# A change to a kernel

A Trainium2 kernel in raw Bass. Each change is traced through the code before it is run; then its result is given, and at the end why.

## The inputs

From the reference program:

~~~python
D_MODEL = 1024
BATCH = 1
SEQ = 1024
DEPTH = 1
CTX_LEN = 256
GRID_W = 64
GLA_HEADS = 4
GLA_DK = 128
GLA_DV = 256
GLA_KW = GLA_HEADS * GLA_DK
GLA_VW = GLA_HEADS * GLA_DV
GATE_RANK = 16
GATE_NORM = 16.0
CHUNK = 64
ROPE_BASE = 10000.0
POOL_WINDOWS = (2, 4, 8, 16)
POOL_GROUPS = 4
POOL_W = D_MODEL
POOL_GW = POOL_W // POOL_GROUPS
EPS = 1e-6
IN_SPLITS = (GLA_KW, GLA_KW, GLA_VW, GLA_VW, GATE_RANK, GATE_RANK, POOL_W, POOL_W, D_MODEL, D_MODEL)
D_IN = 2 * GLA_KW + 2 * GLA_VW + 2 * GATE_RANK + 2 * POOL_W + 2 * D_MODEL
HEAD_DIM = 64
N_HEADS = D_MODEL // HEAD_DIM
N_FOX_HEADS = N_HEADS // 2
N_SB_HEADS = N_HEADS - N_FOX_HEADS
FOX_WIDTH = N_FOX_HEADS * HEAD_DIM
SB_WIDTH = N_SB_HEADS * HEAD_DIM
MIX_WIDTH = FOX_WIDTH + SB_WIDTH
IN_COLS = 3 * FOX_WIDTH + N_FOX_HEADS + 3 * SB_WIDTH
D_FF = ((8 * D_MODEL // 3 + 127) // 128) * 128
CONV_WIDTH = 3
BLOCK_Q = 128
_drawn_inputs = setup_inputs
def setup_inputs(seed=0):
    out = dict(first_inputs(seed))
    for name, value in second_inputs(seed + 1).items():
        if name != "x":
            out[name + "_2"] = value
    return out
def setup_inputs(seed=0):
    import zlib
    import numpy as np
    out = dict(_drawn_inputs(seed))
    spreads = {}
    factors = {'b_mod': 3.776, 'conv_b_2': 5.013}
    for name, (base, spread) in spreads.items():
        noise = np.random.default_rng([zlib.crc32(name.encode()), seed]).standard_normal(out[name].shape)
        drawn = base * np.exp(spread * noise) if base else spread * noise
        out[name] = __import__('jax').numpy.asarray(drawn.astype(out[name].dtype))
    for name, factor in factors.items():
        out[name] = (out[name] * factor).astype(out[name].dtype)
    return out
~~~

## The kernel

This version passes the check below. Parts that the changes do not touch are left out, as marked.

~~~python
import numpy as np
import concourse.bass as bass
from concourse import mybir
F32 = mybir.dt.float32
F32R = mybir.dt.float32r
BF16 = mybir.dt.bfloat16
U8 = mybir.dt.uint8
U16 = mybir.dt.uint16
ALU = mybir.AluOpType
ACT = mybir.ActivationFunctionType
AX = mybir.AxisListType
P = 128
D = 1024
KT = D // P
T = 1024
TT = T // P
TC = 256
NB = 512
EPS = 1e-6
HEADS, DK, DV = 4, 128, 256
RANK = 16
GATE_NORM = 16.0
GRID_W = 64
CH = 128
# ... lines 25 to 56 left out
PRE_JOBS = pre_jobs()
J_LR = len(PRE_JOBS)
J_GLA = J_LR + 1
GLA_JOBS = 10
# ... lines 61 to 71 left out
        self.known, self.at, self.n, self.loop, self.sems = known, {}, {}, {}, {}
# ... lines 73 to 76 left out
    def mark(self, engine, name, ins, turn=None):
        ins.then_inc(self.sems[engine], 1)
        self.n[engine] += 1
        key = (engine, name) if turn is None else (engine, name, turn)
        assert key not in self.at, key
        self.at[key] = (self.n[engine], self.loop.get(engine))
        return ins
    def value(self, engine, name, turn=None):
# ... lines 85 to 88 left out
        if (engine, name) not in table:
# ... lines 90 to 94 left out
        before, per = self.known.get(loop, (0, 1))
        return before + (n - before) + turn * per
    def wait(self, eng, engine, name, turn=None):
        if type(turn) is int and turn < 0:
            return
        eng.wait_ge(self.sems[engine], self.value(engine, name, turn))
    def wait_last(self, eng, engine, names, turn=None):
        self.wait(eng, engine, max(names, key=lambda name: self.value(engine, name, 0)), turn)
# ... lines 103 to 107 left out
        self.before = self.n[engine]
# ... lines 109 to 111 left out
        self.at[self.loop[engine]] = (self.before, per)
# ... lines 113 to 115 left out
def program(nc, a, out, known):
    base = (nc.sbuf_base + 511) // 512 * 512
    KB = 1024
# ... lines 119 to 121 left out
    H = [sb("H_hi", 0, [P, KT, T], F32R), sb("H_lo", 32 * KB, [P, KT, T], F32R)]
# ... lines 123 to 129 left out
    ones = sb("ones", C0 + 1664, [P, P])
# ... lines 131 to 144 left out
    G = [nc.alloc_psum_tensor(f"G{s}", [P, 2 * NB], F32)[:, :] for s in range(2)]
# ... lines 146 to 156 left out
    w_hi_made, w_ready, gemm_done = sem("w_hi_made"), sem("w_ready"), sem("gemm_done")
    S = Steps(known)
    S.start(nc, ("pe", "act", "dve", "pool"))
    engines = {"pe": nc.tensor, "act": nc.scalar, "dve": nc.vector, "pool": nc.gpsimd}
    def passes(slot, mov, tiles, dst, n_cols=T, late=None):
        return products((w_hi[:, slot], w_lo[:, slot]), mov, tiles, dst, n_cols, late)
    def products(weights, mov, tiles, dst, n_cols, late=None):
        (whi, wlo), (hi, lo) = weights, mov
# ... lines 165 to 174 left out
    def gemm(j, slot, mov, freed=None, n_cols=T, kt=KT, pair=None, late=None):
        pe = nc.tensor
        pe.wait_ge(w_ready, j + 1)
        if freed:
            S.wait(pe, *freed)
        passes(slot, mov, range(kt), G[slot] if pair is None else pair, n_cols, late).then_inc(gemm_done, 1)
    def load_w(j, slot, src, kt=KT, first=False):
        if not first:
            nc.sync.wait_ge(w_ready, j - 1)
        nc.sync.dma_start(w_raw[:, slot, 0:kt, :], src).then_inc(w_landed[slot], 16)
    def split_hi(eng, j, slot, landed, kt=KT, first=False):
        eng.wait_ge(w_landed[slot], 16 * (landed - J_GLA // 2))
        if not first:
            eng.wait_ge(gemm_done, j - 1)
# ... lines 189 to 192 left out
    def split_lo(j, slot, kt=KT):
        nc.gpsimd.wait_ge(w_hi_made, j + 1 - J_GLA)
        nc.gpsimd.tensor_tensor(w_lo[:, slot, 0:kt, :], w_raw[:, slot, 0:kt, :],
                                w_hi[:, slot, 0:kt, :].bitcast(F32), ALU.subtract).then_inc(w_ready, 1)
# ... lines 197 to 213 left out
    def take(name, shape, dt=F32, size=None):
        nonlocal o
        n = int(np.prod(shape[1:])) * {F32: 4, F32R: 4, BF16: 2, U8: 1}[dt]
        step = 512 if n >= 4096 else 32
        at = o = (o + step - 1) // step * step
        o = (o + n + 31) // 32 * 32
        assert o <= END, (name, o, END)
        return sb(name, at, shape, dt)
# ... lines 222 to 256 left out
    c_S = sb("c_S", F_at, [P, HEADS, 2, DV])
# ... lines 258 to 271 left out
    pre_w = [(w_hi[:, s, :, :], w_lo[:, s, :, :]) for s in range(2)] + [(w_third[0], w_third[1])]
    pre_w.append((sb("w_fourth_hi", fourth_at, [P, KT, P], F32R), sb("w_fourth_lo", fourth_at + 4 * KB, [P, KT, P], F32R)))
    pre_raw = [sb(f"pre_raw{s}", at, [P, KT, P]) for s, at in enumerate((80 * KB, 84 * KB, 68 * KB, fourth_at + 4 * KB))]
    SLOTS = len(pre_w)
    ALL_PRE = PRE_JOBS + [("lr", 0)]
    BIG = [j for j, (kind, n) in enumerate(PRE_JOBS) if kind in "uz"]
    def pre_src(kind, n):
# ... lines 279 to 282 left out
        if kind == "lr" or n == 0:
            return w_in[W_LR], KT
        at = GLA_JOBS * (n - 1) if n < 5 else GLA_JOBS * ((n - 5) // 2) + 2 + (n - 5) % 2
        return w_in[W_HEAD + at], KT
    def pre_reader(kind, n):
        return "dve" if kind == "p" else "act", (kind, "job", n)
    def pre_load(j):
        src, kt = pre_src(*ALL_PRE[j])
        if j >= SLOTS:
            nc.sync.wait_ge(gemm_done, j - SLOTS + 1)
        nc.sync.dma_start(pre_raw[j % SLOTS][:, 0:kt, :], src).then_inc(pre_landed[j % SLOTS], 16)
    HI_ON_ACT = [j for j, (kind, n) in enumerate(PRE_JOBS) if j >= 3 and (kind == "ctx" or j == CTX_FIRST)]
    def pre_hi(eng, j):
        kt = pre_src(*ALL_PRE[j])[1]
        hi, raw = pre_w[j % SLOTS][0][:, 0:kt, :], pre_raw[j % SLOTS][:, 0:kt, :]
        eng.wait_ge(pre_landed[j % SLOTS], 16 * (j // SLOTS + 1))
        if eng is nc.scalar:
            S.mark("act", ("hi", "w", j), eng.activation(hi, raw, ACT.Copy))
# ... lines 301 to 306 stand in the diff
        nc.gpsimd.tensor_tensor(lo, raw, hi.bitcast(F32), ALU.subtract).then_inc(w_ready, 1)
    def pre_split(j):
        if j not in HI_ON_ACT:
            pre_hi(nc.gpsimd, j)
        pre_lo(j)
    def pre_gemm(j):
        pe, (kind, n) = nc.tensor, ALL_PRE[j]
        pe.wait_ge(w_ready, j + 1)
        if kind == "p":
            S.wait(pe, "dve", ("pooled lo", n // 2, 1))
        if j >= 2:
            S.wait(pe, *pre_reader(*ALL_PRE[j - 2]))
        mov = hc if kind == "ctx" else d_mov if kind == "p" else H
        products(pre_w[j % SLOTS], mov, range(pre_src(kind, n)[1]), G[j % 2], TC if kind == "ctx" else T).then_inc(gemm_done, 1)
    def broadcast(ap, n):
        return ap.to_broadcast([ap.shape[0], ap.shape[1], n])
    def chunks(v, n=8):
        return v.rearrange("p (c t) -> p c t", c=n)
    def chunk_mask(dst, name):
        g = nc.gpsimd
        S.mark("pool", f"{name} ones", g.memset(dst, 1.0))
        S.wait(g, "pool", f"{name} ones")
        S.mark("pool", name, g.memset(chunks(dst)[:, :, 0:1], 0.0))
    HALF = KT // 2
    def turned_into(q):
        return U[0] if q == 5 else G[1][:, NB:2 * NB]
    with nc.Block() as block:
        @block.sync
        def _(sp):
# ... lines 336 to 360 left out
            S.wait(sp, "pool", "gate weights cleared")
            sp.dma_start(wup[0:RANK, 0, :], a["w_gate_up_f"]).then_inc(cpar_landed, 16)
            sp.dma_start(wup[RANK:2 * RANK, 1, :], a["w_gate_up_b"]).then_inc(cpar_landed, 16)
# ... lines 364 to 375 left out
        def _(g):
# ... lines 377 to 379 left out
            S.wait(g, "pool", "ones made")
            for j in range(3):
                pre_split(j)
            S.wait(g, "dve", ("ctx low", 1))
# ... lines 384 to 391 left out
        def _(pe):
# ... lines 393 to 410 left out
            for q in (1, 2, 3):
# ... lines 412 to 415 left out
                if q == 2:
                    S.wait(pe, "pool", "ones made")
# ... lines 418 to 421 left out
            def ctx_product(j, ks):
                pe.wait_ge(w_ready, j + 1)
                whi, wlo = pre_w[j % SLOTS]
# ... lines 425 to 428 left out
            S.wait(pe, "dve", ("ctx low", 0))
# ... lines 430 to 442 left out
            S.wait(pe, "dve", ("ctx low", 1))
            for j in range(2):
                ctx_product(j, range(HALF, KT)).then_inc(gemm_done, 1)
# ... lines 446 to 448 left out
            def ctx_gates(d):
# ... lines 450 to 452 left out
                for hh in range(2):
                    S.wait(pe, *(("act", ("ctx gates", 0, hh)) if d else ("act", ("modulation rows", 5))))
# ... lines 455 to 460 left out
            def turn_values(i):
                S.wait(pe, "act", ("ctx", "job", 6 + 2 * i))
                S.wait(pe, *(("act", ("ctx gates", 1, i)) if i < 2 else ("dve", ("vc", i - 2))))
# ... lines 464 to 474 left out
            def updates(d):
                for h in range(HEADS):
# ... lines 477 to 484 left out
            for j in range(3, J_LR):
                if j == CTX_FIRST:
                    turn_modulation(5)
                    pe.wait_ge(w_ready, j + 1)
                    S.wait(pe, *pre_reader(*ALL_PRE[j - 2]))
                    whi, wlo = pre_w[j % SLOTS]
                    for k in range(KT):
                        S.wait(pe, "dve", ("scaled", k))
                        for w, mov in ((whi, H[0]), (whi, H[1]), (wlo, H[0])):
                            for n in range(2):
                                cols = slice(n * NB, (n + 1) * NB)
                                mm = pe.matmul(G[j % 2][:, cols], w[:, k, :], mov[:, k, cols], start=k == 0 and w is whi and mov is H[0], stop=k == KT - 1 and w is wlo)
                    mm.then_inc(gemm_done, 1)
                else:
                    pre_gemm(j)
                b = BIG.index(j) if j in BIG else None
                if b in (0, 1):
                    ctx_gates(b)
                elif b in (4, 6, 8, 10):
                    turn_values((b - 4) // 2)
                elif b in (11, 12):
                    turn_keys(b - 11)
# ... lines 507 to 513 stand in the diff
            act.wait_ge(par_landed, 16)
            S.wait(act, "pool", "silu place cleared")
            S.mark("act", "silu made", act.activation(silp[:, :, 0:2], par[:, 0:16].rearrange("p (c k) -> p k c", k=KT), ACT.Silu))
            def square(k):
                act.wait_ge(x_landed[k], 16)
                if k in (1, 2):
                    S.wait(act, "dve", "ctx squares added")
# ... lines 521 to 523 left out
            def ctx_high(h):
                S.wait(act, "dve", ("ctx normed", h))
                ks = slice(h * HALF, (h + 1) * HALF)
                S.mark("act", ("ctx high", h), act.activation(hc[0][:, ks, :], cT[:, ks, :], ACT.Copy))
            def modulation_rows(q):
# ... lines 529 to 531 left out
                S.mark("act", ("modulation rows", q), act.activation(mrow[q % 2], U[q % 2], ACT.Copy))
# ... lines 533 to 553 left out
            S.mark("act", "x root", act.activation(rstd, G[0][:, NB:NB + TT], ACT.Sqrt, scale=1.0 / D, bias=epsc))
            modulation_rows(4)
            def evac(j):
                kind, n = ALL_PRE[j]
                act.wait_ge(gemm_done, j + 1)
                src = G[j % 2]
                if kind == "ctx":
                    src = src[:, 0:TC]
                    if n == 0:
                        src, dst = src[0:2 * RANK], lrc[0:2 * RANK]
                        S.wait(act, "pool", "ctx low rank cleared")
# ... lines 565 to 597 left out
            def gates_with_bias(d):
                for hh in range(2):
                    S.wait(act, "pe", ("ctx gates", d, hh))
                    for h in range(2):
                        head = 2 * hh + h
# ... lines 603 to 605 left out
            def gate_logs():
                S.wait(act, "act", ("ctx gates", 1, 1))
# ... lines 608 to 610 left out
                S.wait(act, "act", "ctx gates abs")
# ... lines 612 to 614 left out
                S.wait(act, "act", "ctx gates exp")
# ... lines 616 to 649 left out
        def _(v):
# ... lines 651 to 671 left out
            def ctx_low(h):
                ks = slice(h * HALF, (h + 1) * HALF)
                S.wait(v, "act", ("ctx high", h))
# ... lines 675 to 701 left out
            def norm_step(k, second):
# ... lines 703 to 706 left out
                else:
                    S.wait(v, "act", ("hi", k))
# ... lines 709 to 719 left out
            def decay_sums():
                S.wait(v, "pool", "chunk mask")
                for d in range(2):
                    S.wait(v, "act", ("ctx gate logs", d))
# ... lines 724 to 739 left out
            def states(d):
                if d == 0:
                    S.wait(v, "act", "ctx totals")
                for h in range(HEADS):
# ... lines 744 to 748 left out
                    S.mark("dve", ("ctx state", d, h), v.scalar_tensor_tensor(
                        c_S[:, h, d, :], c_S[:, h, d, :], c_t[:, d, 2 * h + near:2 * h + near + 1], u[:, near * DV:(near + 1) * DV], ALU.mult, ALU.add))
            def pool_windows(t):
# ... lines 752 to 754 left out
                do(("pool sums", t), v.tensor_tensor_scan(cs[:, PAD + 1:], u_in, u_in, 0.0, ALU.add, ALU.bypass))
                do(("pool windows", t), v.tensor_tensor(w, cs[:, PAD + half:PAD + half + T], cs[:, PAD - half:PAD - half + T], ALU.subtract))
                v.wait_ge(inv_landed, 16 * (g + 1))
                do(("pool means", t), v.tensor_tensor(w, w, inv, ALU.mult))
                do(("pooled", t), v.tensor_tensor(w, w, u_in[:, 0:T], ALU.subtract))
            def pooled_parts(g):
                for m in range(2):
                    do(("pooled hi", g, m), v.tensor_copy(d_mov[0][:, m, :], pw[:, m, :]))
                    do(("pooled lo", g, m), v.tensor_tensor(d_mov[1][:, m, :], pw[:, m, :], d_mov[0][:, m, :].bitcast(F32), ALU.subtract))
# ... lines 764 to 766 left out
            for j in range(3, J_LR):
# ... lines 768 to 772 left out
                elif kind == "p":
                    v.wait_ge(gemm_done, j + 1)
# ... lines 775 to 786 left out
                        do(("ctx keys", d), v.tensor_tensor(c_k[d], kc, c_l[d], ALU.mult))
                if b in (5, 7, 9, 11):
                    copy_values((b - 5) // 2)
                elif b in (14, 15):
                    states(b - 14)
            v.wait_ge(const_landed, 48)
            barrier("dve", 2)
# ... lines 794 to 801 stand in the diff
        vT = take("vT", [P, T])
        V = take("V", [P, TT, DV])
        E = [take("exps0", [P, T]), take("exps1", [P, T])]
        X = [take(f"scaled{i}", [P, T]) for i in range(4)]
        probs = take("scores", [P, TT, CH])
        gz = take("silu_zA", [P, 2, T])
        ST = [take("states_f", [P, TT, DV]), take("states_b", [P, TT, DV])]
# ... lines 809 to 811 left out
        tab_landed, wup_landed, s_landed, swapped = sem("tables_landed"), sem("wup_landed"), sem("states_landed"), sem("swap_landed")
        gate_stored, a_stored = sem("gates_stored"), sem("a_stored")
        PAIRS = len(LEVELS) + 2
        o_T = X[2:4]
        b_landed = [sem(f'b_landed{k}') for k in range(KT)]
        o_sq = [t.rearrange("p c t -> p (c t)") for t in KN]
        def gla_job(h, i):
            return J_GLA + GLA_JOBS * h + i
# ... lines 820 to 827 left out
        def _(sp):
            def load_job(j):
                load_w(j, j % 2, slab(w_in, W_HEAD + j - J_GLA))
            sp.wait_ge(gemm_done, J_LR - 2)
            load_job(J_GLA)
            load_job(J_GLA + 1)
            after_phase(sp, 2)
            sp.dma_start(cos, a["cos"]).then_inc(tab_landed, 16)
# ... lines 836 to 844 stand in the diff
                    if h or i > 1:
                        load_job(gla_job(h, i))
                    if i == 5:
                        if h:
                            S.wait(sp, "pe", "o 3", h - 1)
                        for d in range(2):
                            sp.dma_start(ST[d][:, 7 * d, :], s0_d[h, d]).then_inc(s_landed, 16)
                        if h + 1 < HEADS:
                            load_gates(h + 1)
        @block.gpsimd
        def _(g):
            def split_job(j):
# ... lines 857 to 867 stand in the diff
            def turn_to(h, dst_free, name, src, blocks):
                nonlocal turns
                s = turns % 2
                turns += 1
                S.wait(pe, *dst_free)
                for i, b in enumerate(blocks):
# ... lines 874 to 886 stand in the diff
            def level(h, w):
                S.wait(pe, "dve", f"stage {w}", h)
                if w != 2:
                    S.wait(pe, "dve", f"placed {max(w - 2, 0)}", h)
                kx, qx = X[2 * (w % 2)], X[2 * (w % 2) + 1]
                for c in range(TT):
                    mm = pe.matmul(level_bank(w)[:, c * CH:(c + 1) * CH], kx[:, c * CH:(c + 1) * CH], qx[:, c * CH:(c + 1) * CH], start=True, stop=True)
                S.mark("pe", f"level {w}", mm, h)
            def last_job(n):
                j = gla_job(HEADS - 1, 9)
                if n == 0:
                    pe.wait_ge(w_ready, j + 1)
                    S.wait(pe, "act", "gate evac 1", HEADS - 1)
                cols = slice(n * NB, (n + 1) * NB)
                for k in range(KT):
                    for w, m in ((w_hi, H[0]), (w_hi, H[1]), (w_lo, H[0])):
                        mm = pe.matmul(G[1][:, cols], w[:, j % 2, k, :], m[:, k, cols], start=k == 0 and w is w_hi and m is H[0], stop=k == KT - 1 and w is w_lo)
# ... lines 904 to 906 left out
            def o_summed(h):
                S.wait(pe, "dve", "o squares", h)
                for n in range(2):
                    S.wait(pe, "act", f"o {2 + n}", h)
                    mm = pe.matmul(U[n], ones, o_sq[0][:, n * NB:(n + 1) * NB], start=True, stop=True)
                    S.mark("pe", f"o summed {n}", mm, h)
            job(0, 0)
            gates(0, 0)
            job(0, 1)
            gates(0, 1)
            for h in range(HEADS):
# ... lines 918 to 920 left out
                for n in range(2):
                    turn_to(h, ("act", f"summed r{n}", h - 1) if h else ("act", f"gates f{n}", 0), f"v turned 0{n}", vT, range(4 * n, 4 * n + 4))
# ... lines 923 to 927 left out
                for d in range(2):
                    for n in range(2):
                        turn_to(h, ("act", f"V 1{n}" if d == 0 else f"KN 0{n}", h), f"keys turned {d}{n}", X[d], range(4 * n, 4 * n + 4))
# ... lines 931 to 944 left out
                S.wait(pe, "act", f"gates b1", h)
# ... lines 946 to 957 left out
                more = h + 1 < HEADS
                if more:
                    job(h, 9)
                    gates(h + 1, 0)
                    level(h, 7)
                    job(h + 1, 0)
                    gates(h + 1, 1)
                else:
                    last_job(0)
                    level(h, 7)
                    last_job(1).then_inc(gemm_done, 1)
                S.wait(pe, "dve", "placed 7", h)
                S.wait(pe, "dve", f"stage {PAIRS - 1}", h)
                for m in range(2):
                    for n in range(2):
                        i = 2 * m + n
                        S.wait(pe, *(("act", f"o {i - 2}", h) if i >= 2 else ("act", f"gates f{n}", h + 1) if more else ("dve", "placed 6", h)))
                        for c in range(4 * n, 4 * n + 4):
                            dst = U[n][:, (c % 4) * CH:(c % 4 + 1) * CH]
                            cols, f = slice(c * CH, (c + 1) * CH), slice(m * P, (m + 1) * P)
                            pe.matmul(dst, V[:, c, f], probs[:, c, :], start=True, stop=False)
                            pe.matmul(dst, ST[0][:, c, f], X[0][:, cols], start=False, stop=False)
                            mm = pe.matmul(dst, ST[1][:, c, f], X[1][:, cols], start=False, stop=True)
# ... lines 981 to 984 left out
            pe.wait_ge(w_ready, J_BRB + 1)
            S.wait(pe, "act", "gate evac 2", HEADS - 1)
            for k in range(KT):
                S.wait(pe, "dve", ("b lo", k))
                for w, mov in ((w_hi, H[0]), (w_hi, H[1]), (w_lo, H[0])):
                    for n in range(2):
                        cols = slice(n * NB, (n + 1) * NB)
                        mm = pe.matmul(G[0][:, cols], w[:, 0, k, :], mov[:, k, cols], start=k == 0 and w is w_hi and mov is H[0], stop=k == KT - 1 and w is w_lo)
            mm.then_inc(gemm_done, 1)
            o_summed(HEADS - 1)
            S.mark("pe", "phase 3 ended", pe.drain())
# ... lines 996 to 1003 stand in the diff
            def swap():
                for q in range(4):
                    src = q ^ 1
                    act.dma_start(sw[32 * q:32 * q + 32, :], raw[32 * src:32 * src + 32, :]).then_inc(swapped, 16)
            def raw_k(h):
                act.wait_ge(gate_stored, 64 * h)
                evac(h, 0, "raw k", raw)
                S.wait(act, "act", "raw k", h)
                swap()
            def gates(h, d):
                b = col("bgb" if d else "bgf", h)
                S.wait(act, "act", f"exps {PAIRS - 1} {d}", h - 1)
                for n in range(2):
                    S.wait(act, "pe", f"gates {'fb'[d]}{n}", h)
                    S.mark("act", f"gates {'fb'[d]}{n}", act.activation(L[d][:, d + n * NB:d + (n + 1) * NB], S2[:, n * NB:(n + 1) * NB] if d else U[n], ACT.Identity, bias=b), h)
            def gates_abs(h):
                S.wait(act, "act", "gates b1", h)
# ... lines 1021 to 1023 left out
                S.mark("act", "gates abs", i, h)
            def gates_exp(h):
                S.wait(act, "act", "gates abs", h)
                for d in range(2):
                    i = act.activation(E[d], E[d], ACT.Exp, scale=-1.0)
                S.mark("act", "gates exp", i, h)
            def gates_ln(h):
                S.wait(act, "act", "gates exp", h)
                for d in range(2):
                    S.mark("act", f"gate logs {d}", act.activation(E[d], E[d], ACT.Ln, bias=1.0), h)
# ... lines 1034 to 1041 left out
            def o_copy(h, i):
                m, n = i // 2, i % 2
                S.wait(act, "pe", f"o {i}", h)
                S.mark("act", f"o {i}", act.activation(o_T[m][:, n * NB:(n + 1) * NB], U[n], ACT.Copy), h)
# ... lines 1046 to 1053 left out
            def gate(h, i):
# ... lines 1055 to 1060 left out
                S.wait(act, "act", f"gate evac {i}", h)
# ... lines 1062 to 1072 left out
            for h in range(HEADS):
                S.wait(act, "dve", "rope k", h)
                evac(h, 1, "raw q", raw, scale=float(DK) ** -0.5)
                S.wait(act, "act", "raw q", h)
# ... lines 1077 to 1131 left out
            act.wait_ge(gate_stored, 64 * HEADS)
            act.wait_ge(a_stored, 32 * HEADS)
            barrier("act", 3)
        @block.vector
        def _(v):
            def me(name, h):
                S.wait(v, "dve", name, h)
            def rope(h, name, n, dst):
                S.wait(v, "act", f"raw {name}", h)
# ... lines 1141 to 1148 left out
            def logs(h):
                for d in range(2):
                    S.wait(v, "act", f"gate logs {d}", h)
                    S.mark("dve", f"logs {d}", v.scalar_tensor_tensor(L[d][:, d:d + T], L[d][:, d:d + T], 0.0, E[d], ALU.min, ALU.subtract), h)
            def sums(h):
# ... lines 1154 to 1162 left out
                S.mark("dve", "ends f", v.tensor_copy(te[:, 0, :].unsqueeze(2), chunks(L[0][:, 0:T])[:, :, CH - 1:CH]), h)
                S.mark("dve", "ends b", v.tensor_tensor(te[:, 1, :].unsqueeze(2), te[:, 1, :].unsqueeze(2), chunks(L[1][:, 0:T])[:, :, CH - 1:CH], ALU.add), h)
                S.mark("dve", "exponents 0", v.tensor_tensor(chunks(E[0]), broadcast(chunks(F)[:, :, CH - 1:CH], CH), chunks(F), ALU.subtract), h)
            F, B = L[0][:, 0:T], L[1][:, 0:T]
            def stage(h, w, first, second):
# ... lines 1168 to 1171 left out
                for e, src in enumerate((first, second)):
                    S.wait(v, "act", f"exps {w} {e}", h)
                    i = v.tensor_tensor(X[2 * (w % 2) + e], src, E[e], ALU.mult)
                    S.mark("dve", f"stage {w}" if e else f"stage {w} k", i, h)
            def exponents(h, w):
# ... lines 1177 to 1183 left out
                v.tensor_tensor(kl, fb, fl, ALU.subtract)
                S.mark("dve", f"exponents {w} 0", v.tensor_tensor(kr, br, bb, ALU.subtract), h)
                me(f"stage {w - 1}", h)
                v.tensor_tensor(ql, bb, bl, ALU.subtract)
                S.mark("dve", f"exponents {w} 1", v.tensor_tensor(qr, fr, fb, ALU.subtract), h)
            def place(h, w):
                S.wait(v, "pe", f"level {w}", h)
                s2 = chunks(level_bank(w))
                if w == 0:
                    S.mark("dve", "placed 0", v.scalar_tensor_tensor(probs, s2, 2.0, ident.unsqueeze(1).to_broadcast([P, TT, P]), ALU.mult, ALU.mult), h)
                else:
                    me(f"placed {w - 1}", h)
                    S.mark("dve", f"placed {w}", v.copy_predicated(probs, lvl[:, w - 1, :].unsqueeze(1).to_broadcast([P, TT, P]), s2), h)
            def o_squares(h):
                S.wait(v, "act", "o squares 1", h)
                S.mark("dve", "o squares", v.tensor_tensor(o_sq[0], o_sq[0], o_sq[1], ALU.add), h)
            def o_scaled(h):
                S.wait(v, "act", "summed r1", h)
                S.mark("dve", "o rstd", v.reciprocal(o_sq[1], o_sq[1]), h)
                me("o rstd", h)
                for m in range(2):
                    S.mark("dve", f"o normed {m}", v.scalar_tensor_tensor(o_T[m], o_T[m], col("gg", m), o_sq[1], ALU.mult, ALU.mult), h)
                for m in range(2):
                    me(f"o normed {m}", h)
# ... lines 1208 to 1213 stand in the diff
            rope_k(0)
            logs(0)
            sums(0)
            for h in range(HEADS):
                if h:
                    o_scaled(h - 1)
# ... lines 1220 to 1225 left out
                for d in range(2):
                    for i in range(4):
                        S.wait(v, "pe", f"updates {d}{i}", h)
                        for n in range(2):
# ... lines 1230 to 1235 left out
                            S.mark("dve", f"state {d}{i}" if n or i == 3 else f"state {d}{i} 0",
                                   v.scalar_tensor_tensor(ST[d][:, to, :], ST[d][:, c, :], tx[:, d, c:c + 1], U[i % 2][:, n * DV:(n + 1) * DV], ALU.mult, ALU.add), h)
# ... lines 1238 to 1247 left out
                S.mark("dve", f"exponents {PAIRS - 1} 1", v.tensor_tensor(chunks(E[1]), broadcast(te[:, 1, :].unsqueeze(2), CH), chunks(B), ALU.subtract), h)
                place(h, len(LEVELS))
                stage(h, PAIRS - 1, Q, Q)
                if h + 1 < HEADS:
                    rope_k(h + 1)
                    logs(h + 1)
                else:
                    for k in range(KT):
                        S.wait(v, "act", ("b hi", k))
                        S.mark("dve", ("b lo", k), v.tensor_tensor(H[1][:, k, :], H[1][:, k, :].bitcast(F32), H[0][:, k, :].bitcast(F32), ALU.subtract))
# ... lines 1258 to 1284 left out
        def low_parts(j0, first, pairs, kt=KT):
# ... lines 1286 to 1288 left out
        def products_of_8(name, j0, mov, kt=KT, late=None, freed=None):
# ... lines 1290 to 1298 left out
        def residual_act(name, first_wait, fetch=None, squares=True):
# ... lines 1300 to 1303 left out
            with act.Fori(0, KT // 2) as i:
                for m in range(2):
# ... lines 1306 to 1308 left out
                    if squares:
                        S.wait(act, "dve", f"{name} sum {m}", i - 1)
# ... lines 1311 to 1314 left out
        def residual_dve(name, j0, fetched=None, gate=False, squares=True):
# ... lines 1316 to 1320 left out
            with v.Fori(0, KT // 2) as i:
                for m in range(2):
                    v.wait_ge(gemm_done, j0 + 2 * i + m + 1)
# ... lines 1324 to 1329 left out
                    if squares:
                        S.wait(v, "act", f"{name} square {m}", i)
                        S.mark("dve", f"{name} sum {m}", v.tensor_tensor(S2, S2, bs[:, m, :], ALU.add))
                        S.wait(v, "dve", f"{name} sum {m}", i)
# ... lines 1334 to 1337 left out
        def _(sp):
            load_pair(J_BRB, a["w_branch_b"], 0)
            S.wait(sp, "pe", "x used")
            for k in range(KT):
                if k == HALF:
                    sp.wait_ge(gemm_done, J_BRB)
                sp.dma_start(H[1][:, k, :].bitcast(F32), b_d[k]).then_inc(b_landed[k], 16)
# ... lines 1345 to 1352 left out
        def _(pe):
            freed = {1: ("act", "gate evac 3", HEADS - 1), 2: ("dve", "placed 7", HEADS - 1), 3: ("act", "summed r1", HEADS - 1)}
# ... lines 1355 to 1389 left out
        def _(v):
# ... lines 1391 to 1395 left out
            for k in range(KT):
                v.wait_ge(gemm_done, J_BRB + k + 1)
                v.wait_ge(gs_landed[k % 2], 16 * (k // 2) + 16)
                S.mark("dve", "brb job", v.tensor_tensor(X2[:, k, :], BANKS[k % 4], gs[:, k % 2, :], ALU.mult), k)
                S.wait(v, "act", "a hi", k)
# ... lines 1401 to 1403 left out
            with v.Fori(0, KT // 2) as i:
                for m in range(2):
                    k = 2 * i + m
                    v.wait_ge(gemm_done, J_BRA + k + 1)
# ... lines 1408 to 1412 left out
                    S.wait(v, "act", f"mix hi {m}", i)
# ... lines 1414 to 1417 left out
            for k in range(KT):
                v.wait_ge(gemm_done, J_OUT + k + 1)
# ... lines 1420 to 1426 left out
                S.wait(v, "act", "out hi", k)
# ... lines 1428 to 1466 left out
        X = "sf"
# ... lines 1468 to 1517 left out
        def _(sp):
# ... lines 1519 to 1522 left out
            sp.wait_ge(gemm_done, J_OUT2)
# ... lines 1524 to 1531 left out
        def _(g):
            for j in (J_FL, J_ATT, J_ATT + 1):
                split(j, j % 2, j // 2 + 1)
            for j in range(J_ATT + 2, J_OUT2 + 2):
                S.wait(g, "act", "w high", j)
                g.tensor_tensor(w_lo[:, j % 2], w_raw[:, j % 2], w_hi[:, j % 2].bitcast(F32), ALU.subtract).then_inc(w_ready, 1)
# ... lines 1538 to 1540 left out
        def _(pe):
            FL_FIRST = 5
            pe.wait_ge(w_ready, J_FL + 1)
# ... lines 1544 to 1562 left out
            forget_logits(range(FL_FIRST, KT)).then_inc(gemm_done, 1)
# ... lines 1564 to 1566 left out
            def piece(q, p):
                h, part = divmod(p, 3)
                j, half = J_ATT + 3 * q + h // 2, h % 2
                bank = FIRST_BANKS[h] if q == 0 else J
                if part == 0:
                    if half == 0:
                        pe.wait_ge(w_ready, j + 1)
                    if q == 0 and h == 2:
                        S.wait(pe, "dve", "f projected")
                    elif q or h > 3:
                        S.wait(pe, "dve", "evac", 6 * q + h - (2 if q == 0 else 1))
                cols = slice(half * NB, half * NB + NB)
# ... lines 1579 to 1583 left out
                elif part == 2:
                    mm.then_inc(gemm_done, 1)
            def scores(g):
# ... lines 1587 to 1591 left out
                elif tile_of(g - 2)[0] == "f":
                    S.wait(pe, "dve", "first", g - 2)
                else:
                    S.wait(pe, "act", "taken", g - 2)
                if g % TILES == 0:
                    S.wait(pe, "act", "k high", r)
                    S.wait(pe, "dve", "k low", r)
                t = slice(tt * P, (tt + 1) * P)
                for b in range((w + NB - 1) // NB):
                    cols = slice(b * NB, min(w, (b + 1) * NB))
# ... lines 1602 to 1612 left out
            def values(g):
# ... lines 1614 to 1616 left out
                if g == 0:
                    S.wait(pe, "dve", "evac", 5)
# ... lines 1619 to 1627 left out
            def v_turned(r):
                for half in range(2):
                    S.wait(pe, "dve", "evac", 6 * r + 4 + half)
# ... lines 1631 to 1666 left out
            def early(k):
                pe.wait_ge(w_ready, J_OUT2 + k + 1)
                if k == 0:
                    for t in EARLY_TILES:
                        S.wait(pe, "dve", "heads lo", t)
                    S.wait(pe, "dve", "first", STEPS - 1)
# ... lines 1673 to 1690 left out
            late(0, [LATE], False, True).then_inc(gemm_done, 1)
# ... lines 1692 to 1694 left out
            for k in range(1, KT):
                early(k)
                S.wait(pe, "dve", "out2 late", k - 1)
                late(k, range(HEADS), True, True).then_inc(gemm_done, 1)
        @block.scalar
        def _(act):
# ... lines 1701 to 1719 left out
            def w_high(j):
                act.wait_ge(w_landed[j % 2], 16 * (j // 2 + 1 - J_GLA // 2))
                act.wait_ge(gemm_done, j - 1)
                S.mark("act", "w high", act.activation(w_hi[:, j % 2], w_raw[:, j % 2], ACT.Copy), j)
            def q_high(q, hh):
                Qh = SETS[q % 2][0]
                if hh == 0:
                    S.wait(act, "dve", "evac", 6 * q + 1)
# ... lines 1728 to 1730 left out
            def k_high(q):
                Ks = SETS[q % 2][2]
                S.wait(act, "dve", "evac", 6 * q + 3)
# ... lines 1734 to 1747 left out
            def not_taken(g):
                w = (g % TT + 1) * P
                S.wait(act, "pe", "z", g)
                S.wait(act, "dve", "first", g - 2)
# ... lines 1752 to 1756 left out
            def probs(g):
                p = pr[g % 2][:, 0:(g % TT + 1) * P]
                S.wait(act, "dve", "first", g)
# ... lines 1760 to 1776 left out
            for s in range(-TILES - SHIFT, STEPS + 1):
# ... lines 1778 to 1802 left out
                if 0 <= s < STEPS:
                    if X[r % 2] == "s" and m == 4:
                        if r == 0:
                            act.wait_ge(nf_stored, 16)
                        S.wait(act, "dve", "first", s - m - TT - 1)
                        act.dma_start(fsum[0], nf_d[r:r + 1, :].to_broadcast([P, T])).then_inc(nf_landed[0], 16)
                    if X[r % 2] == "f" and m == 1:
                        S.wait(act, "dve", "first", s - m - 1)
                        act.dma_start(fsum[1], nf_d[r:r + 1, :].to_broadcast([P, T])).then_inc(nf_landed[1], 16)
# ... lines 1812 to 1833 left out
            for k in range(KT):
                S.wait(act, "dve", "out2 job", k)
                S.wait(act, "dve", "out2 sum", k - 1)
# ... lines 1837 to 1839 left out
        def _(v):
# ... lines 1841 to 1862 left out
            v.wait_ge(gemm_done, J_FL + 1)
# ... lines 1864 to 1871 left out
            def evac(q, h):
# ... lines 1873 to 1875 left out
                elif m == 1:
                    S.wait(v, "act", "q high 1", q)
                    me("q low", q)
                else:
                    S.wait(v, "act", "k high", q)
# ... lines 1881 to 1883 left out
                else:
                    v.wait_ge(gemm_done, J_ATT + 3 * q + m + 1)
                cols = slice(half * NB, half * NB + NB)
                by = float(HD) ** -0.5 * (-1 if X[q % 2] == "f" else 1) if m == 0 else 1.0
                do("evac", v.scalar_tensor_tensor(qt[:, cols], FIRST_BANKS[h] if q == 0 else J, by, SC[:, cols], ALU.mult, ALU.mult), 6 * q + h)
            def q_low(q):
                Qh, Ql = SETS[q % 2][0:2]
                S.wait(v, "pe", "z", TILES * (q - 1) - 1)
                for hh in range(2):
                    S.wait(v, "act", f"q high {hh}", q)
# ... lines 1894 to 1896 left out
            def k_low(q):
                Ks = SETS[q % 2][2]
                S.wait(v, "act", "k high", q)
# ... lines 1900 to 1912 left out
                    do("first", v.tensor_tensor_reduce(out=p, in0=fsum[hh][:, 0:w], in1=Z[g % 2][:, 0:w], scale=1.0, scalar=1e30,
                                                       op0=ALU.add, op1=ALU.min, accum_out=mn[:, g % 2, :]), g)
# ... lines 1915 to 1919 left out
                    do("first", v.tensor_tensor_scan(left[:, T - w:T][:, ::-1], n_[:, 0:w][:, ::-1], n_[:, 0:w], 1.0, ALU.mult, ALU.bypass), g)
# ... lines 1921 to 1937 left out
            def heads_low(k, src):
                S.wait(v, "act", "heads hi", k)
# ... lines 1940 to 1983 left out
            for k in range(KT):
# ... lines 1985 to 1996 left out
                v.wait_ge(gemm_done, J_OUT2 + k + 1)
# ... lines 1998 to 2003 left out
                S.wait(v, "act", "out2 hi", k)
# ... lines 2005 to 2032 left out
        def _(sp):
# ... lines 2034 to 2039 left out
            for g, f0, nf, up, down in ffn_jobs():
# ... lines 2041 to 2043 left out
                else:
                    load_up(0, 1)
                    sp.wait_ge(gemm_done, up)
# ... lines 2047 to 2052 left out
                    sp.wait_ge(gemm_done, down)
# ... lines 2054 to 2061 left out
        def _(g_):
            def row_low(f):
                S.wait(g_, "act", f"row hi {f}")
# ... lines 2065 to 2079 left out
        def _(pe):
            for g, f0, nf, up, down in ffn_jobs():
# ... lines 2082 to 2098 left out
                if g < LAST:
                    S.wait(pe, "dve", f"up{g} lo", nf - 2)
                    for m, tiles in ((0, range(nf - 1)), (1, range(2)), (0, range(nf - 1, nf)), (1, range(2, nf))):
                        if tiles[0] == 0:
                            pe.wait_ge(w_ready, down + m + 1)
# ... lines 2104 to 2112 left out
                        if tiles[-1] == nf - 1:
                            mm.then_inc(gemm_done, 1)
# ... lines 2115 to 2120 left out
            pe.wait_ge(w_ready, down)
# ... lines 2122 to 2130 left out
            mm.then_inc(gemm_done, 1)
# ... lines 2132 to 2174 left out
        def _(act):
# ... lines 2176 to 2184 left out
            act.wait_ge(w_ready, J_FFN + 2)
# ... lines 2186 to 2226 left out
            for t in range(TT):
# ... lines 2228 to 2235 left out
                S.wait(act, "act", f"first half {t}")
# ... lines 2237 to 2240 left out
        def _(v):
# ... lines 2242 to 2255 left out
            for g, f0, nf, up, down in ffn_jobs():
                S.enter("dve", f"up{g}")
                with v.Fori(0, nf if g < LAST else nf - 1) as f:
                    for m in range(2):
                        k = f + (f0 + m * FT)
                        v.wait_ge(gemm_done, up + 2 * f + m + 1)
# ... lines 2262 to 2273 left out
                    S.wait(v, "act", f"up{g} hi", f)
                    do(f"up{g} lo", v.tensor_tensor(tile2(A[1], f), tile2(A[1], f).bitcast(F32), tile2(A[0], f).bitcast(F32), ALU.subtract))
                S.leave("dve", nf if g < LAST else nf - 1)
                if g < LAST:
                    S.enter("dve", f"down{g}")
                    with v.Fori(0, KT // 2) as i:
                        for m in range(2):
                            k = 2 * i + m
                            v.wait_ge(gemm_done, down + k + 1)
                            do(f"down{g} job {m}", v.tensor_tensor(tile2(X2, k), tile2(X2, k), G[(down + m) % 2], ALU.add))
                    S.leave("dve", KT // 2)
            for m in range(2):
                k = (m + 1) * FT - 1
                v.wait_ge(gemm_done, down - 1 + m)
# ... lines 2288 to 2296 left out
            S.wait(v, "act", "up last hi")
# ... lines 2298 to 2321 left out
def slabs(w, cols, r0=0, kt=KT):
    return np.stack([w[r0:r0 + kt * P, c:c + P].reshape(kt, P, P).transpose(1, 0, 2) for c in cols])
def layout(inputs):
    one = {n: np.asarray(v) for n, v in inputs.items()}
# ... lines 2326 to 2386 left out
~~~

## The check

Each version is built for the chip and then run in the instruction-level simulator with its race detector on. The run must end, and the outputs must be finite and agree with the reference within bounds. A version can fail by a data race, a semaphore race, a deadlock, NaN or inf, wrong values, a read of memory that it has not written, or a refusal by the build. The simulator fills memory that was never written with NaN and refuses most reads of bytes that still belong to an earlier tile. The race detector takes semaphore waits and drains, with what follows from them, as order. Queue order serves between TensorE's matmuls and transposes, except in the row-tile case below; on another engine it does not order a compute instruction's write after an earlier compute instruction's read, whatever the distance. It also counts as data races, when nothing orders them, two engines on one PSUM bank and 32-partition quadrant, reads included; two matmuls from different row tiles of one tiling mode into one bank and quadrant; and two Pool instructions in which different Q7 cores both read or both write the same 16 partitions, the cores being counted from each operand's start partition. A wait on an engine's compute instruction covers its earlier compute instructions. Most reads of SBUF or PSUM bytes last written under another tensor's name are refused, padding included.

## Change 1, to the kernel above

~~~diff
--- before.py
+++ after.py
@@ -301,6 +301,11 @@
         else:
             S.mark("pool", ("hi", "w", j), eng.tensor_tensor(hi, raw, ones.unsqueeze(1).to_broadcast([P, kt, P]), ALU.mult))
     def pre_lo(j):
+        if ALL_PRE[j] == ("lr", 0):
+            whi, raw = pre_w[j % SLOTS][0], pre_raw[j % SLOTS]
+            S.wait(nc.gpsimd, "pool", ("hi", "w", j))
+            nc.gpsimd.tensor_tensor(whi[:, :, 2 * RANK:4 * RANK], raw[:, :, 0:2 * RANK], whi[:, :, 0:2 * RANK].bitcast(F32), ALU.subtract).then_inc(w_ready, 1)
+            return
         kt = pre_src(*ALL_PRE[j])[1]
         (hi, lo), raw = (t[:, 0:kt, :] for t in pre_w[j % SLOTS]), pre_raw[j % SLOTS][:, 0:kt, :]
         S.wait(nc.gpsimd, "act" if j in HI_ON_ACT else "pool", ("hi", "w", j))
@@ -507,7 +512,14 @@
                 elif b in (14, 15):
                     updates(b - 14)
             S.mark("pe", "phase 2 ended", pe.drain())
-            pre_gemm(J_LR)
+            pe.wait_ge(w_ready, J_LR + 1)
+            S.wait(pe, *pre_reader(*ALL_PRE[J_LR - 2]))
+            for k in range(KT):
+                for mov in H:
+                    for n in range(2):
+                        cols = slice(n * NB, (n + 1) * NB)
+                        mm = pe.matmul(G[J_LR % 2][:, cols], pre_w[J_LR % SLOTS][0][:, k, :], mov[:, k, cols], start=k == 0 and mov is H[0], stop=k == KT - 1 and mov is H[1])
+            mm.then_inc(gemm_done, 1)
             after_phase(pe, 2)
         @block.scalar
         def _(act):
@@ -794,8 +806,9 @@
         o = W0
         smask3 = take("smask3", [P, T], BF16)
         cos, sin = take("cos_t", [P, T]), take("sin_t", [P, T])
-        lr = take("lr", [P, T])
-        wuph = take("wup_head", [P, 2, DK])
+        lr = take("lr", [P, T], F32R)
+        wuph, wup_raw = take("wup_head", [P, 2, DK], F32R), take("wup_raw", [P, 2, DK])
+        R = 2 * RANK
         K, Q = take("keys", [P, T]), take("queries", [P, T])
         raw, sw = take("raw", [P, T]), take("swapped", [P, T])
         L = [take("sums_f", [P, T + 8]), take("sums_b", [P, T + 8])]
@@ -836,9 +849,10 @@
             sp.dma_start(sin, a["sin"]).then_inc(tab_landed, 16)
             S.wait(sp, "pool", "head gate weights cleared")
             def load_gates(h):
-                S.wait(sp, "pe", "gates b1", h - 1)
-                sp.dma_start(wuph[0:RANK, 0, :], a["w_gate_up_f"][:, h * DK:(h + 1) * DK]).then_inc(wup_landed, 16)
-                sp.dma_start(wuph[RANK:2 * RANK, 1, :], a["w_gate_up_b"][:, h * DK:(h + 1) * DK]).then_inc(wup_landed, 16)
+                S.wait(sp, "pool", "gate weights", h - 1)
+                for r in (0, R, 2 * R):
+                    sp.dma_start(wup_raw[r:r + RANK, 0, :], a["w_gate_up_f"][:, h * DK:(h + 1) * DK]).then_inc(wup_landed, 16)
+                    sp.dma_start(wup_raw[r + RANK:r + R, 1, :], a["w_gate_up_b"][:, h * DK:(h + 1) * DK]).then_inc(wup_landed, 16)
             load_gates(0)
             for h in range(HEADS):
                 for i in range(GLA_JOBS):
@@ -857,11 +871,21 @@
                 split(j, j % 2, j // 2 + 1)
             split_job(J_GLA)
             after_phase(g, 2)
-            S.mark("pool", "low rank cleared", g.memset(lr, 0.0))
-            S.mark("pool", "head gate weights cleared", g.memset(wuph, 0.0))
+            S.mark("pool", "head gate weights cleared", g.memset(wup_raw, 0.0))
+            def gate_weights(h):
+                g.wait_ge(wup_landed, 96 * h + 96)
+                S.wait(g, "pe", "gates b1", h - 1)
+                S.mark("pool", "gate weights' high part", g.tensor_tensor(wuph, wup_raw, ones.unsqueeze(1).to_broadcast([P, 2, P]), ALU.mult), h)
+                S.wait(g, "pool", "gate weights' high part", h)
+                S.mark("pool", "gate weights", g.tensor_tensor(wuph[2 * R:3 * R], wup_raw[2 * R:3 * R], wuph[2 * R:3 * R].bitcast(F32), ALU.subtract), h)
+                S.wait(g, "pool", "gate weights", h)
             chunk_mask(smask3, "head chunk mask")
+            gate_weights(0)
             for j in range(J_GLA + 1, J_BRB):
                 split_job(j)
+                h, i = divmod(j - J_GLA, GLA_JOBS)
+                if i == 7 and h + 1 < HEADS:
+                    gate_weights(h + 1)
         @block.tensor
         def _(pe):
             turns = 0
@@ -874,13 +898,14 @@
                     mm = pe.transpose(U[s][:, i * P:(i + 1) * P], src[:, b * P:(b + 1) * P], ident)
                 S.mark("pe", name, mm, h)
             def job(h, i):
-                freed = {0: ("act", "gate evac 2", h - 1), 1: ("act", "gate evac 3", h - 1) if h else ("act", "lr"), 2: ("act", "raw k", h),
+                freed = {0: ("act", "gate evac 2", h - 1), 1: ("act", "gate evac 3", h - 1) if h else ("dve", "lr low"), 2: ("act", "raw k", h),
                          3: ("act", "raw q", h), 4: ("act", "vT 0", h), 5: ("act", "vT 1", h), 6: ("act", "zA 0", h),
                          7: ("act", "zA 1", h), 8: ("act", "gate evac 0", h), 9: ("act", "gate evac 1", h)}[i]
                 gemm(gla_job(h, i), i % 2, H, freed)
             def gates(h, d):
-                pe.wait_ge(wup_landed, 32 * h + 32)
-                S.wait(pe, "act", "lr")
+                S.wait(pe, "pool", "gate weights", h)
+                S.wait(pe, "act", "lr high")
+                S.wait(pe, "dve", "lr low")
                 for n in range(2):
                     S.wait(pe, "dve", "placed 7" if d else "placed 6", h - 1)
                     S.mark("pe", f"gates {'fb'[d]}{n}", pe.matmul(S2[:, n * NB:(n + 1) * NB] if d else U[n], wuph[:, d, :], lr[:, n * NB:(n + 1) * NB], start=True, stop=True), h)
@@ -996,8 +1021,13 @@
         @block.scalar
         def _(act):
             act.wait_ge(gemm_done, J_LR + 1)
-            S.wait(act, "pool", "low rank cleared")
-            S.mark("act", "lr", act.activation(lr[0:2 * RANK, :], G[J_LR % 2][0:2 * RANK, :], ACT.Copy))
+            lr_sum, lr_low = X[0][0:R, :], X[1][0:R, :]
+            S.mark("act", "lr of low weights", act.activation(lr_low, G[J_LR % 2][R:2 * R, :], ACT.Copy))
+            S.wait(act, "dve", "lr sum")
+            S.mark("act", "lr first high", act.activation(lr[0:R, :], lr_sum, ACT.Copy))
+            for r in (2 * R, 3 * R):
+                i = act.activation(lr[r:r + R, :], lr_sum, ACT.Copy)
+            S.mark("act", "lr high", i)
             def evac(h, i, name, dst, func=ACT.Copy, **more):
                 act.wait_ge(gemm_done, gla_job(h, i) + 1)
                 S.mark("act", name, act.activation(dst, G[i % 2], func, **more), h)
@@ -1208,6 +1238,11 @@
                     if m == 0:
                         S.wait(v, "act", "zA 1", h)
                     S.mark("dve", f"o scaled {m}", v.tensor_tensor(o_T[m], o_T[m], gz[:, m, :], ALU.mult), h)
+            lr_sum, lr_low = X[0][0:R, :], X[1][0:R, :]
+            S.wait(v, "act", "lr of low weights")
+            S.mark("dve", "lr sum", v.tensor_tensor(lr_sum, G[J_LR % 2][0:R, :], lr_low, ALU.add))
+            S.wait(v, "act", "lr first high")
+            S.mark("dve", "lr low", v.tensor_tensor(lr[R:2 * R, :], lr_sum, lr[0:R, :].bitcast(F32), ALU.subtract))
             v.wait_ge(tab_landed, 32)
             S.wait(v, "pool", "head chunk mask")
             v.wait_ge(const_landed, 48)
~~~

### Trace

1. The diff, hunk by hunk.
- `pre_lo`: for `("lr", 0)`, Pool writes the low part of weight columns 0..31 into columns 32..63 of `whi`, with one `w_ready` increment.
- PE phase 2 end: `pre_gemm(J_LR)` becomes an inline loop with two movers and one weight tile, into G[J_LR % 2].
- Allocation: `lr` and `wuph` become F32R; `wup_raw` (1 KiB per partition) and `R` = 32 are new.
- SP: six DMAs per head into `wup_raw`, waiting on Pool's "gate weights".
- Pool: `memset(lr)` goes; `gate_weights(h)` arrives.
- PE `job` and `gates`: new waits.
- ACT and DVE: a five-step hand-over through X[0] and X[1] builds `lr`.

2. Weights of the low-rank job. Does the low write race the high write? `S.wait(nc.gpsimd, "pool", ("hi", "w", j))` precedes it. `HI_ON_ACT` draws only from PRE_JOBS, so `pre_hi` runs on Pool for J_LR and that mark exists. Columns 0..31 are read and 32..63 written, so nothing overlaps. All operands start at partition 0. The increment count per job is still one, so `w_ready` reaches J_LR+1 as before. The raw slot is read before that increment, and `load_w` for J_GLA+1 waits `w_ready >= J_GLA`, which is J_LR+1. That orders this load after Pool's read of the raw slot.

3. Which slot is it? The indices in the printed code suggest 13 ctx, 16 u/z and 8 p jobs, so J_LR = 37, slot 1, G[1]. J_GLA = 38 then uses slot 0 and G[0]. `split_job(J_GLA)` may run beside the J_LR matmuls, in the other slot. The split of 39 waits `gemm_done >= 38`, which includes J_LR. The whi reads are safe.

4. The inline matmuls. For k=0 with H[0], start is true for n=0 and n=1, two different banks. For k=0 with H[1] start is false. For k=7 with H[1] stop is true. Thus rows 0..31 of G[1] hold w_hi·(H_hi+H_lo) and rows 32..63 hold w_lo·(H_hi+H_lo). Their sum is the wanted product, with even the low-low term. The waits of `pre_gemm` were `w_ready` J_LR+1 and the reader of J_LR-2; both are reproduced, and the "p" wait does not apply.

5. Assembly of `lr`. ACT waits `gemm_done` J_LR+1 and copies G[1][32:64] to X[1][0:32]. DVE waits "lr of low weights" and adds G[1][0:32] to X[1][0:32], giving X[0][0:32]. There is one PSUM input and one SBUF input. ACT waits "lr sum" and writes lr[0:32]; DVE waits "lr first high" and writes lr[32:64] = sum - high, with both SBUF inputs starting at partition 0. ACT also fills lr[64:96] and lr[96:128]. Is a row left unwritten, now that the memset is gone? 32+32+32+32 = 128, so no.
The chain ACT, DVE, ACT, DVE is acyclic. The two engines' reads of bank G[1] touch different quadrants and are ordered anyway. DVE's own read of X[0] after writing it goes through ACT's wait, so the Trainium skill's warning in "VectorE: DVE Perf Modes" about same-engine read-after-write is met.

6. Does the removed wait "low rank cleared" leave ACT unordered with phase 2? That wait came behind Pool's `after_phase(g, 2)`. Now `gemm_done` J_LR+1 fires before `after_phase(pe, 2)`, so alone it shows only that PE's phase 2 ended and what PE had waited for by then. DVE shows `barrier("dve", 2)` and ACT shows `barrier("act", 3)` one phase later; ACT's own phase 2 ending is in left-out lines. The printed lines neither show a missing barrier nor prove one. This stays the residual doubt.

7. Reuse of X[0] and X[1]. ACT reads X[0] up to "lr high". DVE's `rope` first waits "raw k", a later ACT instruction, which covers these reads. DVE's own "lr low" read of X[0] must precede the `stage` and key writes to X. Those follow gate exponents, which follow PE's gates, which wait "lr low". Whether rope writes X is left out.

8. Release of G[1]. job(0,1) now waits ("dve", "lr low"), issued after "lr sum", and "lr sum" itself waited for ACT's read. Both readers are covered. job(0,0) uses G[0] after `after_phase(pe, 2)`.

9. Gate weights. Six DMAs of 16 make 96, matching `96 * h + 96`: 96, 192, 288, 384. Can a later head's increments fill an earlier wait? `load_gates(h)` waits "gate weights" h-1, which itself followed the full 96h, so no. Rows r = 0, 32, 64 take f at r..r+15 in plane 0 and b at r+16..r+31 in plane 1; rows 96..127 and the other halves stay zero from the memset, which SP awaits. `[P, 2, P]` of `ones` matches `wuph` [128, 2, 128]. Rows 64..95 become raw - high, every operand starting at partition 64, after a wait on the high part.

10. The contraction over 128 rows: w_hi·l_hi (0..31), w_hi·l_lo (32..63), w_lo·l_hi (64..95), 0·l_hi (96..127). This is the three-term product. Both operands are F32R.

11. Overwriting `wuph`: `gate_weights(h)` waits PE "gates b1" h-1, the last of the four reads. Next the deadlock question for h=0: SP's `load_gates(0)` needs only the memset, and Pool's `gate_weights(0)` precedes split 39; load 39 was issued earlier. In a middle head, Pool after i=7 needs "gates b1" h, issued before PE's job(h,1), and DMAs that SP issues after load i=5 and "o 3" h-1. PE reaches "o 3" h-1 before job(h,1), without gate weights h+1. PE's gates(h+1,0) comes after job(h,9), later still. For h=3 no call is made. No cycle.

12. Space: wup adds 1024 bytes, a multiple of 512, so alignment adds nothing. END and some of the takes are not shown; the total cannot be formed.

13. Weighing: no printed line gives a fault. The riskiest new access is ACT's early write of X[1] after only `gemm_done` J_LR+1, whose phase 2 barrier is unseen; among printed accesses, the reuse of G[1] is closed by `("dve", "lr low")`. The forecast is a pass, with a data race at the phase edge or a space refusal as the remaining risks.

Verdict before the run: it passes the check (chance of passing: 82 in 100).

### Result

The version passed the check.

## Why change 1 passed

A near version failed with a data race:

~~~text
RaceCondition: Serialization hazard (Pool instruction with Q7 core 0 reading SBUF partitions 64-79 then Pool instruction with Q7 core 4 reading SBUF partitions 64-79): the earlier instruction is Pool instruction #84 and engine Pool is only synchronized with Pool instructions through #83 when the current instruction issues; two Q7 cores both reading, or both writing, the same 16 SBUF partitions at the same time can corrupt data and hang the Pool engine (seen on trn2 hardware). Make the Pool engine wait for the earlier instruction's completion before it issues the current one.
Earlier instruction:
[cut]
~~~

From that version to this one:

~~~diff
--- before.py
+++ after.py
@@ -879,4 +879,5 @@
                 S.wait(g, "pool", "gate weights' high part", h)
                 S.mark("pool", "gate weights", g.tensor_tensor(wuph[2 * R:3 * R], wup_raw[2 * R:3 * R], wuph[2 * R:3 * R].bitcast(F32), ALU.subtract), h)
+                S.wait(g, "pool", "gate weights", h)
             chunk_mask(smask3, "head chunk mask")
             gate_weights(0)
~~~

The easiest place to break is the end of `gate_weights(h)`. Its last Pool instruction takes `wuph[2 * R:3 * R]` and `wup_raw[2 * R:3 * R]`, so its operands start at partition 64. Q7 cores are counted from an operand's start, so core 0 reads partitions 64-79 there. A full-tile Pool instruction starting at partition 0 has core 4 read the same 16 partitions. After `gate_weights(0)`, Pool goes on to `split_job(j)` with j = J_GLA + 1, whose operands, such as `w_raw[:, slot, 0:kt, :]`, start at 0.

The line that keeps this right is the closing `S.wait(g, "pool", "gate weights", h)`. The near version differs only in lacking it, and its message reports core 0, then core 4, on partitions 64-79, with Pool synchronized only through #83 and the earlier instruction #84. Core 0 on partitions 64-79 means that an operand of #84 starts at partition 64, which fits the subtract, and the added wait names that instruction. That #83 is the high-part product and the later instruction the next split is likely; the listing of the pair is cut. The waits printed in `split_hi` and `split_lo` name other events and evidently did not cover #84.

Inside the helper, the wait on "gate weights' high part" separates the start-0 product from the start-64 subtract in the same way. The rule is in the check's text and the message, which calls the hazard seen on trn2 hardware. The simulator pass itself proves nothing about the chip.

The trace in hindsight. The outcome was reached without the risk that decided it. Step 9 noted "every operand starting at partition 64, after a wait on the high part", but treated that only as data order. It did not count Q7 cores and did not look at the next Pool instruction, so the closing wait went unexamined. Step 13's riskiest access, X[1], is not where the near version failed.

Step 3's "J_LR = 37" rests on left-out job lists. Step 11 traced a middle head and leaned on `job(h, 1)`, whose later placement is left out. Step 6's phase edge and step 12's space were open; the pass settles both for this build and simulator run, as well as the deadlock question. A run on the chip: not run.

To carry over. When a change adds a Pool instruction whose operands start at a partition other than 0, map the Q7 cores from that start and check for a completion wait both before it and between it and the next Pool instruction using the same partitions.
